# A change to a kernel

A Trainium2 kernel in raw Bass. Each change is traced through the code before it is run; then its result is given, and at the end why.

## The inputs

From the reference program:

~~~python
D_MODEL = 1024
BATCH = 1
SEQ = 1024
DEPTH = 2
DEC_BATCH = 1
DEC_SEQ = 32
PAST_LEN = 512
CHUNK = 64
QBLOCK = 128
HEAD_DIM = 64
ROPE_THETA = 10000.0
EPS = 1e-6
NEG = -1e30
A_HEADS = 4
A_KV_HEADS = 2
A_GROUP = A_HEADS // A_KV_HEADS
WINDOW = 128
B_HEADS = 4
B_SUB = HEAD_DIM // 2
C_HEADS = 4
C_NOPE = 64
C_ROPE = 32
C_QK = C_NOPE + C_ROPE
C_V = 64
C_Q_RANK = 256
C_KV_RANK = 128
M_HEADS = 4
N_MEM = 256
D_FF = 2816
CONV_W = 3
MIX_WIDTH = A_HEADS * HEAD_DIM + B_HEADS * HEAD_DIM + C_HEADS * C_V + M_HEADS * HEAD_DIM
IN_SIZES = (A_HEADS * HEAD_DIM, A_KV_HEADS * HEAD_DIM, A_KV_HEADS * HEAD_DIM,
            2 * B_HEADS * B_SUB, 2 * B_HEADS * B_SUB, B_HEADS * HEAD_DIM,
            C_Q_RANK, C_KV_RANK, C_ROPE, M_HEADS * HEAD_DIM)
IN_COLS = sum(IN_SIZES)
kernel_name = "hybrid_stream_encoder_step"
~~~

The reference program's inputs, by name, type and shape:

~~~text
x_prompt: float32 [1, 1024, 1024]
x_sample: float32 [1, 32, 1024]
cache_a_k: float32 [2, 1, 128, 2, 64]
cache_a_v: float32 [2, 1, 128, 2, 64]
cache_b_k: float32 [2, 1, 512, 8, 32]
cache_b_v: float32 [2, 1, 512, 4, 64]
cache_c_kv: float32 [2, 1, 512, 128]
cache_c_pe: float32 [2, 1, 512, 32]
cache_mem_k: float32 [2, 1, 256, 4, 64]
cache_mem_v: float32 [2, 1, 256, 4, 64]
state_conv: float32 [2, 1, 2, 5632]
mem_prompt: float32 [1, 256, 1024]
norm1_g: float32 [2, 1024]
w_in: float32 [2, 1024, 1952]
a_qn_g: float32 [2, 64]
a_kn_g: float32 [2, 64]
a_sinks: float32 [2, 4]
b_qn_g: float32 [2, 32]
b_kn_g: float32 [2, 32]
b_lambda: float32 [2, 4, 32]
b_subln_g: float32 [2, 64]
c_cq_g: float32 [2, 256]
c_ckv_g: float32 [2, 128]
c_wuq: float32 [2, 256, 384]
c_wukv: float32 [2, 128, 512]
c_qn_g: float32 [2, 96]
c_kn_g: float32 [2, 96]
m_norm_g: float32 [2, 1024]
m_wkv: float32 [2, 1024, 512]
m_qn_g: float32 [2, 64]
m_kn_g: float32 [2, 64]
w_o: float32 [2, 1024, 1024]
norm2_g: float32 [2, 1024]
f_win: float32 [2, 1024, 5632]
f_conv_w: float32 [2, 3, 5632]
f_conv_b: float32 [2, 5632]
f_wout: float32 [2, 2816, 1024]
~~~

## The kernel

This version passes the check below. Parts that the changes do not touch are left out, as marked.

~~~python
import concourse.bass as bass
from concourse import mybir
F32 = mybir.dt.float32
F32R = mybir.dt.float32r
ALU = mybir.AluOpType
ACT = mybir.ActivationFunctionType
AX = mybir.AxisListType
P = 128
DEPTH, D, SEQ, DEC, PAST = 2, 1024, 1024, 32, 512
KC = D // P
T = SEQ + DEC
PT_TILES = SEQ // P
TILES = PT_TILES + 1
# ... lines 14 to 20 left out
NMEM = 256
ROPE_COLS = 144
COL = dict(aq=0, akv=256, bq=512, bk=768, bv=1024, cq=1280, ckv=1536, mq=1696)
PW = 256
def build_program(nc, I, O, consts):
# ... lines 26 to 28 left out
    R_H = R_C + 11520
    R_X = R_H + 2 * KC * T * 4
    R_Q = R_X + KC * T * 4
    R_V = R_Q + KC * T * 4
    R_W = R_V + 13 * 256 * 4
    R_END = 229344
    names = [0]
    class Region:
        def __init__(self, start, end):
            self.at, self.end = start, end
        def take(self, name, shape, dtype=F32):
            n = 4
            for s in shape[1:]:
                n *= s
            names[0] += 1
            t = nc_alloc(f"{name}_{names[0]}", list(shape), dtype, offset=self.at)
# ... lines 45 to 50 stand in the diff
    head_mean_w = rc.take("head_mean_w", [P, P])
# ... lines 52 to 65 left out
    k_st = Region(R_X, R_Q).take("k_st", [P, 8, SEQ], F32R)
# ... lines 67 to 72 left out
    q2_hi = Region(R_Q, R_V).take("q2_hi", [P, 2, T], F32R)
# ... lines 74 to 80 stand in the diff
    R_W2 = R_W + 5120
    ps = nc.alloc_psum_tensor("ps", [P, 8, 512], F32)
    x_spill = nc.dram_tensor("x_spill", [P, KC * T], F32, kind="Internal").ap()
    o_dram = nc.dram_tensor("o_spill", [KC * P, T], F32, kind="Internal").ap()
    o_tok_dram = nc.dram_tensor("o_tok_spill", [T, 512], F32, kind="Internal").ap()
    all_sems = []
    def sem(name):
        all_sems.append(nc.alloc_semaphore(name))
        return all_sems[-1]
    class S:
# ... lines 91 to 94 left out
        small_loaded = sem("small_loaded")
        data_loaded0 = sem("data_loaded0")
        data_loaded1 = sem("data_loaded1")
        out0 = sem("out0")
        out1 = sem("out1")
        out2 = sem("out2")
        out3 = sem("out3")
        hi_done = sem("hi_done")
        lo_done = sem("lo_done")
        z_done = sem("z_done")
        z_copied = sem("z_copied")
        sq_done = sem("sq_done")
# ... lines 107 to 112 stand in the diff
        res_out0 = sem("res_out0")
# ... lines 114 to 118 left out
        s_done = sem("s_done")
        nm_done = sem("nm_done")
        exp_done = sem("exp_done")
# ... lines 122 to 148 left out
        o_copied = sem("o_copied")
# ... lines 150 to 166 left out
    def end_of_block():
        nc.all_engine_barrier(sems_to_clear=sem_range)
    def chain(eng, sem):
        count = [0]
        def link(ins):
            count[0] += 1
            ins.then_inc(sem, 1)
            eng.wait_ge(sem, count[0])
        return link
# ... lines 176 to 184 left out
            def _(pool):
                pool.memset(ident[:, :], 0.0).then_inc(S.pool_step, 1)
                pool.wait_ge(S.pool_step, 1)
                pool.affine_select(out=ident[:, :], in_=ident[:, :], compare_op=ALU.not_equal, fill=1.0, base=0,
                                   pattern=[[-1, P]], channel_multiplier=1).then_inc(S.pool_step, 1)
            @block.sync
            def _(sp):
                sp.dma_start(x_in[:, 0:PT_TILES, :], I["x_prompt"][0].rearrange("(t p) d -> p t d", p=P)).then_inc(S.data_loaded0, 16)
                sp.dma_start(x_in[0:DEC, PT_TILES, :], I["x_sample"][0]).then_inc(S.data_loaded1, 16)
                sp.dma_start(rope[:, 0:PT_TILES, :], consts["rope"].rearrange("(t p) c -> p t c", p=P)).then_inc(S.small_loaded, 16)
                sp.dma_start(rope[0:DEC, PT_TILES, :], consts["rope"][PAST:PAST + DEC, :]).then_inc(S.small_loaded, 16)
                sp.wait_ge(S.small_loaded, 32)
# ... lines 197 to 221 left out
            def _(dve):
                dve.memset(mean_w[:, :], 1.0 / D)
                dve.memset(eps_c[:, :], EPS)
                dve.memset(head_mean_w[:, :], 0.0).then_inc(S.dve_step, 1)
                dve.wait_ge(S.dve_step, 1)
                dve.memset(head_mean_w[0:64, 0:64], 1.0 / HD)
                dve.memset(head_mean_w[64:128, 64:128], 1.0 / HD)
                add_squares(dve, sq)
# ... lines 230 to 240 left out
        def __init__(self, col0, banks, w):
            self.col0, self.banks = col0, banks
            self.root = w.take("root", [P, T])
            self.rinv = w.take("rinv", [P, T])
            self.h = w.take("h", [P, 2, T])
# ... lines 246 to 302 left out
        def sync(self, sp):
            layer, rows = self.layer, self.rows
            cw = I["f_conv_w"][layer].rearrange("j (c p) -> j c p", p=P)
            c2 = 2 * FC
            sp.dma_start(rows[2 * c2:2 * c2 + 8, 0, :], I["norm1_g"][layer].rearrange("(c p) -> c p", p=P)).then_inc(S.par_loaded, 16)
            sp.dma_start(rows[0:c2, 0, :], cw[0]).then_inc(S.par_loaded, 16)
            sp.dma_start(rows[c2:2 * c2, 0, :], cw[1]).then_inc(S.par_loaded, 16)
            sp.dma_start(rows[2 * c2 + 8:2 * c2 + 16, 0, :], I["norm2_g"][layer].rearrange("(c p) -> c p", p=P)).then_inc(S.par_loaded, 16)
            sp.dma_start(rows[2 * c2 + 16:2 * c2 + 24, 0, :], I["m_norm_g"][layer].rearrange("(c p) -> c p", p=P)).then_inc(S.par_loaded, 16)
            sp.dma_start(self.mem[:, :, :], I["mem_prompt"][0].rearrange("(t p) d -> p t d", p=P)).then_inc(S.mem_loaded, 16)
# ... lines 313 to 328 left out
        def sync_end(self, sp):
            sp.wait_ge(S.x_spilled, 16)
# ... lines 331 to 347 left out
        def tensor_rest(self, pe):
            for n in (1, 2):
                self.columns(pe, n)
# ... lines 351 to 405 left out
    class Piece:
        def __init__(self, p):
            self.product, self.zw, self.w_col, self.over_w = p["product"], p["zw"], p["w_col"], p["over_w"]
            self.copies, self.zsw, self.H, self.hd = p["copies"], p["zsw"], p["H"], p["hd"]
            self.rope_half, self.rope_first, self.rope_extra = p["rope_half"], p["rope_first"], p["rope_extra"]
            self.gain, self.cached, self.raw, self.stack, self.to = p["gain"], p["cached"], p["raw"], p["stack"], p["to"]
            self.res_out, self.v_out, self.placed = p["res_out"], p["v_out"], p["placed"]
            self.steps, self.n_el, self.computed, self.nblk, self.bw = p["steps"], p["n_el"], p["computed"], p["nblk"], p["bw"]
            self.gain_t, self.scale = None, p["scale"]
# ... lines 415 to 418 left out
        def splits(self):
            return self.stack in ("hhll", "hlhl")
# ... lines 421 to 431 stand in the diff
        r_n = max([p.n_el * nt for p in normed if p.rope_half for _, nt, _ in p.steps] +
# ... lines 433 to 439 stand in the diff
# ... lines 440 to 445 left out
# ... lines 446 to 455 stand in the diff
# ... lines 456 to 466 left out
        z_i = count(lambda p: p.computed)
# ... lines 468 to 476 left out
        w_pieces = [p for p in pieces if p.w_col is not None]
# ... lines 478 to 480 left out
        for i, p in enumerate(holders):
            if p.w_col is not None:
                if i == 0:
# ... lines 484 to 490 stand in the diff
# ... lines 491 to 516 left out
        def wait_bank(eng, x):
# ... lines 518 to 520 left out
            else:
# ... lines 522 to 530 stand in the diff
                    for kk in range(4):
                        if n:
                            sp.wait_ge(S.lo_done, 4 * (n - 1) + kk + 1)
# ... lines 534 to 545 stand in the diff
                n_v = 0
                for g, (p, s) in enumerate(G):
# ... lines 548 to 563 left out
                    if results_out(g):
                        sp.wait_ge(S.res_done, n_i[g] + 1)
                        for to, src in results_out(g):
                            sp.dma_start(to, src).then_inc(res_sem[n_i[g] % 2], 16)
# ... lines 568 to 571 left out
                for n in range(max(0, len(normed_steps) - 2), len(normed_steps)):
                    if sent(n):
# ... lines 574 to 582 stand in the diff
                    t0, nt, r = p.steps[s]
                    z = z_i[g]
# ... lines 585 to 591 stand in the diff
                                pe.wait_ge(S.data_loaded0, n_late)
                    if p.placed:
                        q, qs = p.placed(s)
# ... lines 595 to 601 stand in the diff
                            for k in range(KC):
                                if s == 0 and j == 0 and k % 2 == 0:
                                    pe.wait_ge(S.lo_done, 4 * w_pieces.index(p) + k // 2 + 1)
                                if norm and g == first_of[id(w_pieces[0])] and j == 0:
                                    norm.wait_low(pe, k)
                                pe.matmul(out, h_hi[:, k, c:c + r], w_hi[:, k, :], start=(k == 0), stop=False)
# ... lines 608 to 613 stand in the diff
# ... lines 614 to 620 left out
                    for n, (j, b, m) in enumerate(turned(g)):
# ... lines 622 to 624 left out
                        for i in range(m):
# ... lines 626 to 638 left out
                            last = pe.transpose(ps[0:p.bw, 4 + x % 4, i * P:i * P + r], src, ident[0:r, 0:r])
# ... lines 640 to 657 stand in the diff
                        act.wait_ge(w_sem[kk], 16 * (n + 1))
# ... lines 659 to 665 stand in the diff
# ... lines 666 to 669 left out
                    act.wait_ge(S.z_done, z_i[g] + 1)
# ... lines 671 to 680 stand in the diff
# ... lines 681 to 685 left out
                    act.wait_ge(S.z_copied, z_i[g] + 1)
# ... lines 687 to 702 left out
                def place(g):
                    p, s = G[g]
# ... lines 705 to 710 stand in the diff
                        if p.after:
                            src, hi, _ = after_views(g)
                            act.copy(hi, src).then_inc(S.tr_copied, 1)
# ... lines 714 to 735 left out
                for g in range(NG):
# ... lines 737 to 742 left out
                    if not early:
                        if g >= 1:
                            place(g - 1)
                        high(g)
# ... lines 747 to 754 stand in the diff
                def split(p):
                    n = w_pieces.index(p)
                    for kk in range(4):
# ... lines 758 to 764 stand in the diff
                    if p.scale is not None:
# ... lines 766 to 803 left out
                def results(g):
# ... lines 805 to 831 left out
                    else:
                        ins = dve.tensor_tensor(rg, ug, gb, ALU.mult)
# ... lines 834 to 856 left out
                for g in range(NG):
# ... lines 858 to 860 left out
                    if g >= 1:
# ... lines 862 to 869 stand in the diff
                for i, g in enumerate(steps):
# ... lines 871 to 879 left out
                    pool.wait_ge(S.z_copied, z_i[g] + 1)
# ... lines 881 to 885 left out
# ... lines 886 to 892 stand in the diff
        return [(zs, bank)]
    def frames(p_out, s_out, layer, pat="h d"):
        def f(t0, nt):
# ... lines 896 to 898 left out
# ... lines 899 to 908 stand in the diff
        es = w.take("es", [P, 2, 4])
        rden = w.take("rden", [P, 4, 4])
        osb = w.take("osb", [P, 4, 2 * P])
        one_head = tok is not None
        NJ = len(jobs)
        pv_jobs = [j for j in range(NJ) if not diff or j % 2 == 1]
        NPV = len(pv_jobs)
# ... lines 916 to 937 left out
        def n_out(p):
            return len(jobs[pv_jobs[p]]["out"])
# ... lines 940 to 950 left out
        o_sem = (S.out0, S.out1, S.out2, S.out3)
# ... lines 952 to 957 left out
        def upto(j, far):
            last = min(j + far, NJ - 1)
# ... lines 960 to 968 stand in the diff
                    if before(j):
                        pe.wait_ge(S.exp_done, before(j))
# ... lines 971 to 1033 left out
                for j in range(NJ + 1):
                    while issued <= (upto(j, 2) if j < NJ else NJ - 1):
# ... lines 1036 to 1049 stand in the diff
                    jb = jobs[j]
                    r, kn, nh = jb["rows"], jb["keys"], len(jb["heads"])
                    dve.wait_ge(S.s_done, j + 1)
# ... lines 1053 to 1109 left out
                for j in range(NJ):
# ... lines 1111 to 1114 left out
                    if p < NPV and pv_jobs[p] == j:
# ... lines 1116 to 1125 stand in the diff
                        pool.wait_ge(S.den_ready, j + 1)
# ... lines 1127 to 1134 stand in the diff
                    act.wait_ge(S.nm_done, j + 1)
                    if j >= 4:
                        if diff and j % 2 == 0:
                            act.wait_ge(S.p_ready, (j - 4) // 2 + 1)
                        else:
                            act.wait_ge(S.pt_done, first_group[sum(1 for q in pv_jobs if q <= j - 4)])
# ... lines 1141 to 1164 left out
                p = 0
# ... lines 1166 to 1171 stand in the diff
                            take_out(act, p - 2)
                        p += 1
# ... lines 1174 to 1202 stand in the diff
                kn = (t + 1) * P if prompt else PAST + DEC
# ... lines 1204 to 1231 left out
    def group_m(layer):
        norm = FirstNorm(layer)
        def mem_product(pe, t, r, out):
            for k in range(KC):
                last = pe.matmul(out, norm.mem_t[:, k, t * P:(t + 1) * P], w_mem[:, k, :], start=(k == 0), stop=(k == KC - 1))
# ... lines 1237 to 1243 stand in the diff
                  res_out=lambda t0, nt, r, rv: [(O["p_mem_k"][layer, 0, t0 * P:(t0 + 1) * P].rearrange("p h d -> p (h d)").unsqueeze(1), rv)],
                  v_out=lambda t0, nt, r: [(O["p_mem_v"][layer, 0, t0 * P:(t0 + 1) * P].rearrange("p h d -> p (h d)"), v_m[:, t0, :])]),
            piece(PAIRS, w_col=COL["mq"], copies=zs_copy, zsw=256, H=4, hd=HD, gain=I["m_qn_g"][layer], scale=HD ** -0.5,
                  stack="after", to=lambda t: (q2_hi, q2_lo, t * P)),
            piece([(0, 1, P), (1, 1, P)], H=4, hd=HD, cached=lambda s: kc[:, s, :],
                  stack="after", to=lambda t: (mk_hi, mk_lo, NMEM + t * P)),
        ], R_W2,
# ... lines 1251 to 1260 stand in the diff
        kc = Region(R_W + 16384, R_END).take("kc", [P, 4, 256])
        def v_tiles(t0, nt):
            a = t0 if t0 < PT_TILES else 12
            return slice(a, a + nt)
        bv = piece(PAIRS, w_col=COL["bv"], copies=lambda t0, nt, r, bank, zs: [(v_big[0:r, v_tiles(t0, nt), :], bank)],
                   v_out=lambda t0, nt, r: [(vo(t0, nt), v_big[0:r, v_tiles(t0, nt), :])])
        bq = piece(PAIRS, w_col=COL["bq"], copies=zs_copy, zsw=256, H=8, hd=32, rope_half=16, gain=I["b_qn_g"][layer],
                   scale=32 ** -0.5, stack="hlhl", to=lambda t: (q_st, 0, t * P))
        bk = piece(PAIRS, w_col=COL["bk"], copies=zs_copy, zsw=256, H=8, hd=32, rope_half=16, gain=I["b_kn_g"][layer],
                   stack="hhll", to=lambda t: (k_st, 0, t * P) if t < PT_TILES else (k_s, 0, PAST),
                   res_out=lambda t0, nt, r, rv: [(ko(t0, nt), rv)])
        cached = piece([(t, 1, P) for t in range(4)], H=8, hd=32, cached=lambda s: kc[:, s, :].rearrange("p (h d) -> p h d", d=32),
                       stack="hhll", to=lambda t: (k_s, 0, t * P))
# ... lines 1274 to 1286 stand in the diff
        def a_v_out(t0, nt, r):
# ... lines 1288 to 1298 left out
        def a_k_out(t0, nt, r, rv):
            if t0 == PT_TILES - 2:
                return [(O["p_a_k"][layer, 0].rearrange("p h d -> p (h d)"), rv[:, 1, :])]
# ... lines 1302 to 1308 stand in the diff
                  copies=lambda t0, nt, r, bank, zs: [(zs, bank[:, :, 0:128]), (v_a[0:r, v_tiles(t0, nt), :], bank[:, :, 128:256])],
                  stack="after", to=lambda t: (ak_hi, ak_lo, t * P if t < PT_TILES else SEQ + P),
# ... lines 1311 to 1322 stand in the diff
        late = Region(R_W2 + 16384 + 1024, R_END)
        w_ukv = late.take("w_ukv", [P, 512])
        lat_in = late.take("lat_in", [P, 4, P])
        cpe_s = late.take("cpe_s", [P, 4, 32])
        end = Region(R_END - 3072, R_END)
# ... lines 1328 to 1338 left out
        ckv = piece(PAIRS, w_col=COL["ckv"], zsw=160, copies=lambda t0, nt, r, bank, zs: [(zs, bank[:, :, 0:160])],
                    H=1, hd=128, rope_extra=True, gain=I["c_ckv_g"][layer], stack="plain", to=lambda t: (ckv_t, None, t * P),
# ... lines 1341 to 1353 left out
        pieces = [
            cq, q_up, ckv,
            keys(SINGLES[:-1], lambda t, r: ckv_t[:, t * P:t * P + r], lambda t, r: cpe_all[0:r, t, :], lambda t: t,
                 lambda s: (ckv, s // 2), lambda t: (k_st[:, 0::2, :], k_st[:, 1::2, :], t * P)),
            lat,
            keys([(t, 1, P) for t in range(4)] + [(4, 1, DEC)],
# ... lines 1360 to 1363 left out
        order = [(cq, s) for s in range(5)]
# ... lines 1365 to 1377 stand in the diff
                last = pe.matmul(ps[:, s0 + b, 0:BAND], lh, rh_[:, b * BAND:(b + 1) * BAND],
# ... lines 1379 to 1390 left out
        w_hi = w.take("w_hi", [P, 3, KC, P], F32R)
        w_lo = w.take("w_lo", [P, 3, KC, P], F32R)
        o_tok = w.take("o_tok", [P, TILES, 512])
        order = [0, 1, 6, 7, 4, 5, 2, 3]
# ... lines 1395 to 1397 left out
        w_sem = (S.w_loaded0, S.w_loaded1)
# ... lines 1399 to 1583 left out
        w_hi = w.take("w_hi", [P, 3, 1024], F32R)
        w_lo = w.take("w_lo", [P, 3, 1024], F32R)
# ... lines 1586 to 1595 left out
        w_sem = (S.w_loaded0, S.w_loaded1)
# ... lines 1597 to 1853 left out
                def multiply(i, j):
                    q = j // 2
                    dve.wait_ge(S.silu_done, 2 * i + q + 1)
                    dve.wait_ge(S.conv_done, 4 * i + j + 1)
                    if not (kind(i) == "first" and q == 0):
                        dve.wait_ge(S.act_lo, 2 * i + q)
                    dve.tensor_tensor(prod[:, 0:SEQ], cv[:, 0, 0:SEQ], cv[:, 1, 0:SEQ], ALU.mult)
                    dve.tensor_tensor(prod[:, SEQ:T], cv[:, 0, SEQ + 2:UPC - 2], cv[:, 1, SEQ + 2:UPC - 2], ALU.mult).then_inc(S.prod_done, 1)
# ... lines 1862 to 1916 left out
    def finish():
        w = Region(R_Q, R_END)
        yo = w.take("yo", [P, 2, D])
        with nc.Block() as block:
# ... lines 1921 to 1932 left out
            def _(act):
                for t in range(TILES):
                    r = tile_rows(t)
                    for g in range(2):
                        n = 2 * t + g
                        act.wait_ge(S.tr_done, n + 1)
                        if t >= 2 and g == 0:
                            act.wait_ge((S.out0, S.out1)[t % 2], 16 * (t // 2))
                        act.copy(yo[0:r, t % 2, g * 512:(g + 1) * 512], ps[0:r, n % 4, :]).then_inc(S.tr_copied, 1)
            @block.sync
            def _(sp):
                for t in range(TILES):
                    r = tile_rows(t)
                    sp.wait_ge(S.tr_copied, 2 * t + 2)
                    dst = O["y_prompt"][0, t * P:(t + 1) * P, :] if t < PT_TILES else O["y_sample"][0]
                    sp.dma_start(dst, yo[0:r, t % 2, :]).then_inc((S.out0, S.out1)[t % 2], 16)
                sp.wait_ge(S.out0, 16 * 5)
                sp.wait_ge(S.out1, 16 * 4)
# ... lines 1951 to 1959 stand in the diff
# ... lines 1960 to 1973 left out
    parts = []
# ... lines 1975 to 1982 left out
def kernel(**inputs):
# ... lines 1984 to 1988 left out
    arrays, ins, outs, consts = {}, {}, {}, {}
    for name in _INS:
        a = _np.ascontiguousarray(inputs[name])
        arrays[f"in_{name}"] = a
        ins[name] = nc.dram_tensor(f"in_{name}", a.shape, _mybir.dt.from_np(a.dtype), kind="ExternalInput").ap()
# ... lines 1994 to 1996 left out
    for name, shape in _OUTS:
        outs[name] = nc.dram_tensor(f"out_{name}", shape, _mybir.dt.float32, kind="ExternalOutput").ap()
# ... lines 1999 to 2001 left out
~~~

## The check

Each version is built for the chip and then run in the instruction-level simulator with its race detector on. The run must end, and the outputs must be finite and agree with the reference within bounds. A version can fail by a data race, a semaphore race, a deadlock, NaN or inf, wrong values, a read of memory that it has not written, or a refusal by the build. The simulator fills memory that was never written with NaN and refuses most reads of bytes that still belong to an earlier tile.

## Change 1, to the kernel above

~~~diff
--- before.py
+++ after.py
@@ -45,6 +45,17 @@
             self.at += (n + 31) // 32 * 32
             assert self.at <= self.end, (name, self.at - self.end)
             return t
+    class Regions:
+        def __init__(self, *regions):
+            self.regions = regions
+        def take(self, name, shape, dtype=F32):
+            n = 4
+            for s in shape[1:]:
+                n *= s
+            for r in self.regions:
+                if r.at + (n + 31) // 32 * 32 <= r.end:
+                    return r.take(name, shape, dtype)
+            raise AssertionError(name)
     rc = Region(R_C, R_H)
     ident = rc.take("ident", [P, P])
     mean_w = rc.take("mean_w", [P, P])
@@ -74,7 +85,9 @@
     q2_lo = Region(R_Q + 8 * T, R_V).take("q2_lo", [P, 2, T], F32R)
     v_big = Region(R_V, R_W).take("v_big", [P, 13, 256])
     sumsq = Region(R_V, R_W).take("sumsq", [P, T])
-    v_am = Region(R_W, R_END).take("v_am", [P, 10 * 128])
+    R_VAM = R_W + 47104
+    R_GAIN = R_VAM + 5120
+    v_am = Region(R_VAM, R_GAIN).take("v_am", [P, 10 * 128])
     v_a = v_am[:, :].rearrange("p (t c) -> p t c", c=128)
     v_m = v_am[:, 0:1024].rearrange("p (t c) -> p t c", c=256)
     ckv_t = Region(R_W, R_END).take("ckv_t", [P, T])
@@ -107,6 +120,8 @@
         ss_done = sem("ss_done")
         rt_done = sem("rt_done")
         dve_step = sem("dve_step")
+        att_step = sem("att_step")
+        loads_done = sem("loads_done")
         fin_done = sem("fin_done")
         tr_low = sem("tr_low")
         res_done = sem("res_done")
@@ -421,11 +436,19 @@
         @property
         def after(self):
             return self.stack in ("after", "after96")
-    def pieces_block(layer, pieces, start, loads=(), late_loads=(), norm=None, order=None, over_results=None, results_size=0):
+    class Stage:
+        def __init__(self, **parts):
+            self.sync, self.tensor, self.scalar = parts["sync"], parts["tensor"], parts["scalar"]
+            self.vector, self.gpsimd, self.hooks = parts["vector"], parts["gpsimd"], parts["hooks"]
+    def pieces_stage(layer, pieces, start, loads=(), late_loads=(), norm=None, order=None, over_results=None, results_size=0,
+                     joint=None, work=None, gains=None):
         w = Region(start, R_END)
         w_hi = w.take("w_hi", [P, KC, PW], F32R)
         w_lo = w.take("w_lo", [P, KC, PW], F32R)
+        w_raw = Region(start + KC * PW * 4, R_END).take("w_raw", [P, KC, PW])
+        w = work or w
         stage = w.take("stage", [P, 4, 2, PW])
+        z_bank = joint["z_bank"] if joint else 0
         normed = [p for p in pieces if p.normed]
         z_n = max(p.zsw * nt for p in normed for _, nt, _ in p.steps)
         e_n = max(p.n_el * nt for p in normed for _, nt, _ in p.steps)
@@ -433,7 +456,7 @@
                   [64])
         h_n = max(p.H * nt for p in normed for _, nt, _ in p.steps)
         s_n = max([p.nblk * p.bw * nt for p in pieces if p.splits for _, nt, _ in p.steps] + [0])
-        results_end = w.at + results_size
+        results_end = w.at + results_size if results_size else 0
         zs = w.take("zs", [P, 2, z_n])
         sq = w.take("sq", [P, e_n])
         u = w.take("u", [P, e_n])
@@ -446,10 +469,11 @@
         ss = w.take("ss", [P, 2, h_n])
         rt = w.take("rt", [P, 2, h_n])
         ri = w.take("ri", [P, h_n])
-        w.at = max(w.at, results_end)
+        if results_size:
+            w.at = max(w.at, results_end)
         spl = w.take("spl", [P, s_n], F32R) if s_n else None
         for p in normed:
-            p.gain_t = w.take("gain", [P, p.hd])
+            p.gain_t = (gains or w).take("gain", [P, p.hd])
         G = order or [(p, s) for p in pieces for s in range(len(p.steps))]
         NG = len(G)
         at = {(id(p), s): g for g, (p, s) in enumerate(G)}
@@ -484,7 +508,8 @@
                     start_split = p
                 else:
                     split_after[last_of[id(holders[i - 1])]] = p
-        n_small = 16 * (len(normed) + len(loads))
+        n_small = 16 * len(normed)
+        n_loads = 16 * len(loads)
         res_sem = (S.res_out0, S.res_out1)
         w_sem = (S.w_loaded0, S.w_loaded1, S.w_loaded2, S.w_loaded3)
         def results_out(g):
@@ -522,9 +547,22 @@
                 eng.wait_ge(S.tr_copied, x + 1)
         def sent(n):
             return 16 * sum(len(results_out(normed_steps[q])) for q in range(n % 2, n + 1, 2))
-        with nc.Block() as block:
-            @block.sync
-            def _(sp):
+        def first_weights(sp):
+            wv = I["w_in"][layer].rearrange("(k p) n -> p k n", p=P)[:, :, w_pieces[0].w_col:w_pieces[0].w_col + PW]
+            for kk in range(4):
+                sp.dma_start(w_raw[:, 2 * kk:2 * kk + 2, :], wv[:, 2 * kk:2 * kk + 2, :]).then_inc(w_sem[kk], 16)
+        def first_gains(sp):
+            for p in normed:
+                sp.dma_start(p.gain_t[:, :], p.gain.partition_broadcast(P)).then_inc(S.small_loaded, 16)
+        def first_high(act, kk):
+            act.wait_ge(w_sem[kk], 16)
+            act.copy(w_hi[:, 2 * kk:2 * kk + 2, :], w_raw[:, 2 * kk:2 * kk + 2, :]).then_inc(S.hi_done, 1)
+        def first_low(dve, kk):
+            dve.wait_ge(S.hi_done, kk + 1)
+            dve.tensor_tensor(w_lo[:, 2 * kk:2 * kk + 2, :], w_raw[:, 2 * kk:2 * kk + 2, :],
+                              w_hi[:, 2 * kk:2 * kk + 2, :].bitcast(F32), ALU.subtract).then_inc(S.lo_done, 1)
+        if True:
+            def sync(sp):
                 def load_weights(p):
                     n = w_pieces.index(p)
                     wv = I["w_in"][layer].rearrange("(k p) n -> p k n", p=P)[:, :, p.w_col:p.w_col + PW]
@@ -534,12 +572,10 @@
                         sp.dma_start(stage[:, kk, :, :], wv[:, 2 * kk:2 * kk + 2, :]).then_inc(w_sem[kk], 16)
                 if norm:
                     norm.sync(sp)
-                if not norm:
-                    load_weights(w_pieces[0])
-                for p in normed:
-                    sp.dma_start(p.gain_t[:, :], p.gain.partition_broadcast(P)).then_inc(S.small_loaded, 16)
+                if not joint:
+                    first_gains(sp)
                 for to, src in loads:
-                    sp.dma_start(to, src).then_inc(S.small_loaded, 16)
+                    sp.dma_start(to, src).then_inc(S.loads_done, 16)
                 if norm:
                     load_weights(w_pieces[0])
                     norm.sync_rest(sp)
@@ -574,9 +610,10 @@
                         sp.wait_ge(res_sem[n % 2], sent(n))
                 if n_small:
                     sp.wait_ge(S.small_loaded, n_small)
-            @block.tensor
-            def _(pe):
-                def multiply(g):
+                if n_loads:
+                    sp.wait_ge(S.loads_done, n_loads)
+            if True:
+                def multiply(pe, g):
                     p, s = G[g]
                     if not p.computed:
                         return
@@ -585,7 +622,7 @@
                     if z >= 2:
                         pe.wait_ge(S.z_copied, z - 1)
                     if p.w_col is None and s == 0:
-                        pe.wait_ge(S.small_loaded, n_small)
+                        pe.wait_ge(S.loads_done, n_loads)
                         if late_loads:
                             n_late = 16 * len(late_loads)
                             if g > first_of[id(w_pieces[-1])]:
@@ -595,7 +632,7 @@
                         pe.wait_ge(S.tr_copied, tr_n[at[id(q), qs] + 1])
                     for j in range(nt):
                         c = (t0 + j) * P
-                        out = ps[0:r, z % 2, j * p.zw:(j + 1) * p.zw]
+                        out = ps[0:r, z_bank + z % 2, j * p.zw:(j + 1) * p.zw]
                         if p.w_col is None:
                             last = p.product(pe, t0 + j, r, out)
                         else:
@@ -608,6 +645,7 @@
                                 pe.matmul(out, h_hi[:, k, c:c + r], w_lo[:, k, :], start=False, stop=False)
                                 last = pe.matmul(out, h_lo[:, k, c:c + r], w_hi[:, k, :], start=False, stop=(k == KC - 1))
                     last.then_inc(S.z_done, 1)
+            def tensor(pe):
                 def turn(g):
                     p, s = G[g]
                     t0, nt, r = p.steps[s]
@@ -640,18 +678,20 @@
                         last.then_inc(S.tr_done, 1)
                 if norm:
                     norm.tensor(pe)
-                for g in range(min(2, NG)):
-                    multiply(g)
-                    if norm and g == 0:
-                        norm.tensor_rest(pe)
+                if not joint:
+                    for g in range(2):
+                        multiply(pe, g)
+                        if norm and g == 0:
+                            norm.tensor_rest(pe)
                 for g in range(NG):
                     if g + 2 < NG:
-                        multiply(g + 2)
+                        multiply(pe, g + 2)
                     if norm and g == 0:
                         pe.wait_ge(S.cols_copied, 3)
+                    if joint and g == 0:
+                        pe.wait_ge(S.o_copied, joint["outs"])
                     turn(g)
-            @block.scalar
-            def _(act):
+            def scalar(act):
                 def split(p):
                     n = w_pieces.index(p)
                     for kk in range(4):
@@ -659,7 +699,7 @@
                         act.copy(w_hi[:, 2 * kk:2 * kk + 2, :], stage[:, kk, :, :]).then_inc(S.hi_done, 1)
                 if norm:
                     norm.scalar(act)
-                if start_split is not None:
+                if start_split is not None and not joint:
                     split(start_split)
                 def take(g):
                     p, s = G[g]
@@ -671,10 +711,10 @@
                     if p.normed and n >= 2:
                         act.wait_ge(S.res_done, n - 1)
                     if p.v_out is None and p.cached is None and s == 0 and p.w_col is None:
-                        act.wait_ge(S.small_loaded, n_small)
+                        act.wait_ge(S.loads_done, n_loads)
                         if late_loads and g > first_of[id(w_pieces[-1])]:
                             act.wait_ge(S.data_loaded0, 16 * len(late_loads))
-                    bank = ps[0:r, z_i[g] % 2, 0:nt * p.zw].rearrange("p (t c) -> p t c", c=p.zw)
+                    bank = ps[0:r, z_bank + z_i[g] % 2, 0:nt * p.zw].rearrange("p (t c) -> p t c", c=p.zw)
                     zv = zs[0:r, n % 2, 0:nt * p.zsw].rearrange("p (t c) -> p t c", c=p.zsw) if p.normed else None
                     for to, src in p.copies(t0, nt, r, bank, zv):
                         last = act.copy(to, src)
@@ -705,6 +745,9 @@
                     t0, nt, r = p.steps[s]
                     if norm and g == 0:
                         act.wait_ge(S.x_spilled, 16)
+                    if joint and g == 0:
+                        for q in range(4):
+                            act.wait_ge(joint["o_sem"][q], joint["sent"][q])
                     for n, (j, b, m) in enumerate(turned(g)):
                         x = tr_n[g] + n
                         act.wait_ge(S.tr_done, x + 1)
@@ -747,8 +790,7 @@
                     if g + 1 < NG:
                         root(g + 1)
                 place(NG - 1)
-            @block.vector
-            def _(dve):
+            def vector(dve):
                 link = chain(dve, S.dve_step)
                 if norm:
                     norm.vector(dve)
@@ -758,7 +800,7 @@
                         dve.wait_ge(S.hi_done, 4 * n + kk + 1)
                         dve.tensor_tensor(w_lo[:, 2 * kk:2 * kk + 2, :], stage[:, kk, :, :],
                                           w_hi[:, 2 * kk:2 * kk + 2, :].bitcast(F32), ALU.subtract).then_inc(S.lo_done, 1)
-                if start_split is not None:
+                if start_split is not None and not joint:
                     split(start_split)
                 dve.wait_ge(S.small_loaded, n_small)
                 for p in normed:
@@ -862,8 +904,7 @@
                         low_turned(g - 1)
                     low(g)
                 low_turned(NG - 1)
-            @block.gpsimd
-            def _(pool):
+            def gpsimd(pool):
                 if norm:
                     norm.pool_low(pool)
                 steps = [g for g in range(NG) if G[g][0].rope_first]
@@ -886,7 +927,8 @@
                     pool.tensor_tensor(b[:, :, 16:32], x1, sin, ALU.mult).then_inc(S.pool_step, 1)
                     pool.wait_ge(S.pool_step, i + 1)
                     pool.tensor_tensor(z[:, :, p.hd - 32:p.hd], a, b, ALU.add).then_inc(S.pre_rotated, 1)
-        end_of_block()
+        return Stage(sync=sync, tensor=tensor, scalar=scalar, vector=vector, gpsimd=gpsimd,
+                     hooks=dict(weights=first_weights, gains=first_gains, high=first_high, low=first_low, multiply=multiply))
     PAIRS = [(2 * i, 2, P) for i in range(4)] + [(PT_TILES, 1, DEC)]
     SINGLES = [(t, 1, P) for t in range(PT_TILES)] + [(PT_TILES, 1, DEC)]
     def zs_copy(t0, nt, r, bank, zs):
@@ -899,10 +941,10 @@
             o = s_out[layer, 0]
             return (o.rearrange(f"p {pat} -> p ({pat})") if pat != "c" else o).unsqueeze(1)
         return f
-    def attention_block(jobs, v_of, products, nk, start, pt_start=None, sinks=False, diff=False, tok=None):
-        w = Region(start, R_END)
-        prob = w.take("prob", [P, 4, 1024])
-        pt = (w if pt_start is None else Region(pt_start, R_END)).take("pt", [P, 2, 9, P])
+    def attention_stage(jobs, v_of, products, nk, w, prob_at=None, pt_at=None, sinks=False, diff=False, tok=None, tiles=range(TILES),
+                        nxt=None, at=3):
+        prob = (prob_at or w).take("prob", [P, 4, 1024])
+        pt = (pt_at or w).take("pt", [P, 2, 9, P])
         mx = w.take("mx", [P, 4])
         nm = w.take("nm", [P, 4, 4])
         rsum = w.take("rsum", [P, 4, 4])
@@ -960,9 +1002,12 @@
             if last + 1 < NJ and all(short(i) for i in range(j, last + 2)):
                 return last + 1
             return last
-        with nc.Block() as block:
-            @block.tensor
-            def _(pe):
+        if one_head:
+            sent = [16 * len(range(q, TILES, 4)) for q in range(4)]
+        else:
+            sent = [16 * sum(n_out(x) for x in range(q, NPV, 4)) for q in range(4)]
+        if True:
+            def tensor(pe):
                 def scores(j):
                     jb = jobs[j]
                     r, q0, k0, kn = jb["rows"], jb["q_col"], jb["k_col"], jb["keys"]
@@ -1036,14 +1081,18 @@
                         scores(issued)
                         issued += 1
                     if p < NPV and pv_jobs[p] == j - 1:
+                        if nxt and p == NPV - 1:
+                            pe.wait_ge(S.exp_done, NJ - 1)
+                            nxt.hooks["multiply"](pe, 0)
                         turn(p)
                         if p >= 1:
                             values(p - 1)
                         p += 1
+                if nxt:
+                    nxt.hooks["multiply"](pe, 1)
                 values(NPV - 1)
-            @block.vector
-            def _(dve):
-                link = chain(dve, S.dve_step)
+            def vector(dve):
+                link = chain(dve, S.att_step)
                 def slot(j):
                     return ps[0:jobs[j]["rows"], banks(j)[0]:banks(j)[-1] + 1, :].rearrange("p a b -> p (a b)")
                 def maximum(j):
@@ -1116,10 +1165,11 @@
                         p += 1
                         if p >= 4:
                             out_copy(p - 4)
+                    if nxt and 0 <= j - at < 4:
+                        nxt.hooks["low"](dve, j - at)
                 for q in range(max(0, NPV - 3), NPV):
                     out_copy(q)
-            @block.gpsimd
-            def _(pool):
+            def gpsimd(pool):
                 for j in range(NJ):
                     r, kn, nh = jobs[j]["rows"], jobs[j]["keys"], len(jobs[j]["heads"])
                     if nh > 1:
@@ -1127,8 +1177,7 @@
                         v = prob[0:r, j % 4, :].rearrange("p (h c) -> p h c", c=256)[:, :, 0:kn]
                         pool.tensor_tensor(v, v, rden[0:r, j % 2, 0:nh].unsqueeze(2).broadcast_to([r, nh, kn]),
                                            ALU.mult).then_inc(S.p_ready, 1)
-            @block.scalar
-            def _(act):
+            def scalar(act):
                 def exponent(j):
                     jb = jobs[j]
                     r, kn, nh = jb["rows"], jb["keys"], len(jb["heads"])
@@ -1166,6 +1215,8 @@
                 for j in range(NJ + 1):
                     if j + 1 < NJ:
                         exponent(j + 1)
+                    if nxt and 0 <= j - at < 4:
+                        nxt.hooks["high"](act, j - at)
                     if p < NPV and pv_jobs[p] == j - 1:
                         turned_copy(p)
                         if diff and p >= 2:
@@ -1174,29 +1225,80 @@
                 if diff:
                     for q in (NPV - 2, NPV - 1):
                         take_out(act, q)
-            @block.sync
-            def _(sp):
+            def sync(sp):
+                if nxt:
+                    nxt.hooks["gains"](sp)
+                    if one_head:
+                        sp.wait_ge(S.s_done, 8)
+                    nxt.hooks["weights"](sp)
                 if one_head:
-                    for t in range(TILES):
+                    for n, t in enumerate(tiles):
                         r = tile_rows(t)
-                        sp.wait_ge(S.o_copied, 4 * t + 4)
-                        sp.dma_start(o_tok_dram[t * P:t * P + r, tok:tok + 256], osb[0:r, t % 4, :]).then_inc(o_sem[t % 4], 16)
-                    for q in range(4):
-                        sp.wait_ge(o_sem[q], 16 * len(range(q, TILES, 4)))
+                        sp.wait_ge(S.o_copied, 4 * n + 4)
+                        sp.dma_start(o_tok_dram[t * P:t * P + r, tok:tok + 256], osb[0:r, n % 4, :]).then_inc(o_sem[n % 4], 16)
                     return
                 for p in range(NPV):
                     jb = jobs[pv_jobs[p]]
                     sp.wait_ge(S.o_copied, p + 1)
                     for (row, nrow, col, ncol, src) in jb["out"]:
                         sp.dma_start(o_dram[row:row + nrow, col:col + ncol], src(osb[:, p % 4, :])).then_inc(o_sem[p % 4], 16)
-                for q in range(min(4, NPV)):
-                    sp.wait_ge(o_sem[q], 16 * sum(n_out(x) for x in range(q, NPV, 4)))
+            def sync_end(sp):
+                for q in range(4):
+                    sp.wait_ge(o_sem[q], sent[q])
+        return Stage(sync=sync, tensor=tensor, scalar=scalar, vector=vector, gpsimd=gpsimd, hooks=dict(sync_end=sync_end))
+    def one_stage(st):
+        with nc.Block() as block:
+            @block.sync
+            def _(sp):
+                st.sync(sp)
+                if "sync_end" in st.hooks:
+                    st.hooks["sync_end"](sp)
+            @block.tensor
+            def _(pe):
+                st.tensor(pe)
+            @block.scalar
+            def _(act):
+                st.scalar(act)
+            @block.vector
+            def _(dve):
+                st.vector(dve)
+            @block.gpsimd
+            def _(pool):
+                st.gpsimd(pool)
         end_of_block()
+    def joint_stages(att, nxt):
+        with nc.Block() as block:
+            @block.sync
+            def _(sp):
+                att.sync(sp)
+                nxt.sync(sp)
+                att.hooks["sync_end"](sp)
+            @block.tensor
+            def _(pe):
+                att.tensor(pe)
+                nxt.tensor(pe)
+            @block.scalar
+            def _(act):
+                att.scalar(act)
+                nxt.scalar(act)
+            @block.vector
+            def _(dve):
+                att.vector(dve)
+                nxt.vector(dve)
+            @block.gpsimd
+            def _(pool):
+                att.gpsimd(pool)
+                nxt.gpsimd(pool)
+        end_of_block()
+    def joint_of(n_outs, z_bank, sent):
+        return dict(outs=n_outs, z_bank=z_bank, sent=sent, o_sem=(S.out0, S.out1, S.out2, S.out3))
+    FOUR_HEADS = joint_of(TILES, 2, [16 * 2 * len(range(q, TILES, 4)) for q in range(4)])
+    ONE_HEAD = joint_of(4 * TILES, 0, [16 * len(range(q, TILES, 4)) for q in range(4)])
     lower = slice(0, 64)
     upper = slice(64, P)
-    def single_jobs(n_heads, v_head, k_s):
+    def single_jobs(n_heads, v_head, k_s, tiles=range(TILES)):
         out = []
-        for t in range(TILES):
+        for t in tiles:
             for h in range(n_heads):
                 prompt = t < PT_TILES
                 r = tile_rows(t)
@@ -1237,7 +1339,7 @@
             return last
         w_mem = Region(R_W2, R_END).take("w_mem", [P, KC, 512])
         kc = Region(R_W2 + 16384, R_END).take("kc", [P, 2, 256])
-        pieces_block(layer, [
+        one_stage(pieces_stage(layer, [
             piece([(0, 1, P), (1, 1, P)], product=mem_product, over_w=True, zw=512, zsw=256, H=4, hd=HD,
                   copies=lambda t0, nt, r, bank, zs: [(zs, bank[:, :, 0:256]), (v_m[:, t0:t0 + 1, :], bank[:, :, 256:512])],
                   gain=I["m_kn_g"][layer], stack="after", to=lambda t: (mk_hi, mk_lo, t * P),
@@ -1251,10 +1353,13 @@
             loads=[(w_mem[:, :, :], I["m_wkv"][layer].rearrange("(k p) n -> p k n", p=P)),
                    (v_m[:, 2:4, :], I["cache_mem_v"][layer, 0].rearrange("(t p) h d -> p t (h d)", p=P))],
             late_loads=[(kc[:, :, :], I["cache_mem_k"][layer, 0].rearrange("(t p) h d -> p t (h d)", p=P))],
-            norm=norm)
-        attention_block(quad_jobs(768, "m"), lambda kt: v_m[:, kt, :],
-                        lambda h: [(h, 2 * h), (h, 2 * h + 1)], P, R_W2)
-    def group_b(layer):
+            norm=norm))
+    def four_head_room():
+        return dict(w=Region(R_Q + 16 * T, R_V), prob_at=Region(R_X + 9472, R_Q))
+    def attention_m(nxt):
+        return attention_stage(quad_jobs(768, "m"), lambda kt: v_m[:, kt, :],
+                               lambda h: [(h, 2 * h), (h, 2 * h + 1)], P, nxt=nxt, **four_head_room())
+    def pieces_b(layer):
         vo = frames(O["p_b_v"], O["s_b_v"], layer)
         ko = frames(O["p_b_k"], O["s_b_k"], layer)
         k_s = Region(R_W + 24576, R_END).take("k_s", [P, 8, PAST + DEC], F32R)
@@ -1274,13 +1379,19 @@
         order = [(p, s) for p in (bq, bk) for s in range(5)]
         for s in range(4):
             order += [(bv, s), (cached, s)]
-        pieces_block(layer, [bq, bk, bv, cached], R_W, order=order + [(bv, 4)], over_results=k_s, results_size=17408,
+        return pieces_stage(layer, [bq, bk, bv, cached], R_W, order=order + [(bv, 4)], over_results=k_s, results_size=17408,
+                     joint=FOUR_HEADS, gains=Region(R_GAIN, R_END),
                      loads=[(v_big[:, 8:12, :], I["cache_b_v"][layer, 0].rearrange("(t p) h d -> p t (h d)", p=P))],
                      late_loads=[(kc[:, :, :], I["cache_b_k"][layer, 0].rearrange("(t p) h d -> p t (h d)", p=P))])
-        attention_block(single_jobs(8, lambda h: h // 2, k_s), lambda kt: v_big[:, kt, :],
-                        lambda h: [(h, h)], P, R_W, pt_start=R_W + 24576 + 17408, diff=True, tok=0)
-    def group_a(layer):
-        kc = Region(R_W2 + 16384, R_END).take("kc", [P, P])
+    def attention_b(nxt):
+        k_s = Region(R_W + 24576, R_END).take("k_s", [P, 8, PAST + DEC], F32R)
+        tiles = [PT_TILES] + list(range(PT_TILES))
+        return attention_stage(single_jobs(8, lambda h: h // 2, k_s, tiles), lambda kt: v_big[:, kt, :],
+                               lambda h: [(h, h)], P, Region(R_W, R_W + 20992), pt_at=Region(R_W + 41984, R_END), diff=True, tok=0,
+                               tiles=tiles, nxt=nxt, at=16)
+    def pieces_a(layer):
+        room = Regions(Region(R_W, R_W + 16384), Region(R_W + 20992, R_W + 24064), Region(R_W + 40960, R_VAM))
+        kc = Region(R_W + 24064, R_W + 24576).take("kc", [P, P])
         def v_tiles(t0, nt):
             a = t0 if t0 < PT_TILES else 9
             return slice(a, a + nt)
@@ -1302,7 +1413,7 @@
             if t0 == PT_TILES:
                 return [(O["s_a_k"][layer, 0, P - DEC:P].rearrange("p h d -> p (h d)"), rv[:, 0, :])]
             return []
-        pieces_block(layer, [
+        return pieces_stage(layer, [
             piece(PAIRS, w_col=COL["aq"], copies=aq_copies, zsw=256, H=4, hd=HD, rope_half=32, gain=I["a_qn_g"][layer], scale=HD ** -0.5,
                   stack="after", to=lambda t: (q2_hi, q2_lo, t * P)),
             piece(PAIRS, w_col=COL["akv"], zsw=128, H=2, hd=HD, rope_half=32, gain=I["a_kn_g"][layer],
@@ -1311,12 +1422,13 @@
                   res_out=a_k_out, v_out=a_v_out),
             piece([(0, 1, P)], H=2, hd=HD, cached=lambda s: kc[:, :],
                   stack="after", to=lambda t: (ak_hi, ak_lo, SEQ)),
-        ], R_W2,
+        ], R_W + 24576, joint=ONE_HEAD, work=room, gains=Region(R_GAIN, R_END),
             loads=[(v_a[:, 8, :], I["cache_a_v"][layer, 0].rearrange("p h d -> p (h d)"))],
             late_loads=[(kc[:, :], I["cache_a_k"][layer, 0].rearrange("p h d -> p (h d)"))])
-        attention_block(quad_jobs(0, "a"), lambda kt: v_a[:, kt, :],
-                        lambda h: [(h, 2 * (h // 2)), (h, 2 * (h // 2) + 1)], P, R_W2, sinks=True)
-    def group_c(layer):
+    def attention_a(nxt):
+        return attention_stage(quad_jobs(0, "a"), lambda kt: v_a[:, kt, :],
+                               lambda h: [(h, 2 * (h // 2)), (h, 2 * (h // 2) + 1)], P, sinks=True, nxt=nxt, **four_head_room())
+    def pieces_c(layer):
         co = frames(O["p_c_kv"], O["s_c_kv"], layer, "c")
         po = frames(O["p_c_pe"], O["s_c_pe"], layer, "c")
         k_s = Region(R_W2, R_END).take("k_s", [P, 8, PAST + DEC], F32R)
@@ -1365,13 +1477,16 @@
         for s in range(5):
             order += [(q_up, 2 * s), (ckv, s)] + ([(q_up, 2 * s + 1)] if s < 4 else [])
         order += [(p, s) for p in pieces[3:] for s in range(len(p.steps))]
-        pieces_block(layer, pieces, R_W2, order=order,
+        return pieces_stage(layer, pieces, R_W2, order=order, joint=FOUR_HEADS,
             loads=[(w_uq[:, :, :], I["c_wuq"][layer].rearrange("(k p) n -> p k n", p=P))],
             late_loads=[(w_ukv[:, :], I["c_wukv"][layer]),
                         (lat_in[:, :, :], I["cache_c_kv"][layer, 0].rearrange("(t p) c -> p t c", p=P)),
                         (cpe_s[:, :, :], I["cache_c_pe"][layer, 0].rearrange("(t p) c -> p t c", p=P))])
-        attention_block(single_jobs(4, lambda h: h, k_s), lambda kt: v_big[:, kt, :],
-                        lambda h: [(2 * h, 2 * h), (2 * h, 2 * h + 1), (2 * h + 1, 2 * h)], 96, R_W2 + 17408, tok=256)
+    def attention_c():
+        k_s = Region(R_W2, R_END).take("k_s", [P, 8, PAST + DEC], F32R)
+        return attention_stage(single_jobs(4, lambda h: h, k_s), lambda kt: v_big[:, kt, :],
+                               lambda h: [(2 * h, 2 * h), (2 * h, 2 * h + 1), (2 * h + 1, 2 * h)], 96,
+                               Region(R_W2 + 17408, R_END), tok=256)
     def dense(pe, wh, wl, kidx, first_k, last_k, rhs_hi, rhs_lo, s0):
         for n, (lh, rh_) in enumerate(((wh, rhs_hi), (wh, rhs_lo), (wl, rhs_hi))):
             for b in range(BANDS):
@@ -1951,9 +2066,13 @@
     setup()
     with nc.Fori(0, DEPTH) as layer:
         group_m(layer)
-        group_b(layer)
-        group_a(layer)
-        group_c(layer)
+        b = pieces_b(layer)
+        joint_stages(attention_m(b), b)
+        a = pieces_a(layer)
+        joint_stages(attention_b(a), a)
+        c = pieces_c(layer)
+        joint_stages(attention_a(c), c)
+        one_stage(attention_c())
         w_o_block(layer)
         ffn_block(layer)
     finish()
~~~

### Trace

1. The hunks, in order.
- `Regions` takes each buffer from the first of several ranges with room.
- `v_am` moves from R_W to R_VAM = R_W+47104, 5120 bytes; R_GAIN = R_W+52224.
- New semaphores are `att_step` and `loads_done`.
- `pieces_block` becomes `pieces_stage`, with `joint`, `work`, `gains`, `w_raw` and `z_bank`.
- Hooks load and split the first weights and run the first two multiplies.
- Attention becomes a stage with `nxt`, `at` and `tiles`. B runs the decode tile first.
- Pairs (m,b), (b,a) and (a,c) each share one block.
- Attention m and a move prob to R_X+9472, and the rest to R_Q+16T.

2. Does attention m fit its new places? prob takes 4·1024·4 = 16384 bytes, so R_X+9472 to R_X+25856, below 33792. The keys of group a cover SEQ+P+DEC = 1184 columns; if they are one high and one low row set (their allocation is left out), they take 2·1184·4 = 9472, ending where prob begins. The second range has 33792−16896 = 16896 bytes. pt takes 2·9·128·4 = 9216, osb 4096, and the visible small tiles a few hundred. q2 ends at R_Q+16T. These fit, apart from any small tile left out.

3. First weights of b in block m: `w_hi` R_W..+8192, and `w_raw` at +8192, which is `w_lo`. Attention m reads v_m at 47104..51200 and nothing below. `first_high` waits `w_sem[kk]` ≥ 16. `first_low` waits `hi_done` ≥ kk+1, then writes `w_lo` over `w_raw` with equal element positions and strides. The high copy has already read `w_raw`. PE waits `lo_done` ≥ k//2+1. Ordered.

4. Can the hooks deadlock? With at=3 and NJ=9, ACT and DVE place them at j = 3..6. SP starts the loads before its output loop, so no wait there depends on PE's last turn. For b, at=16 and NJ=72 place them at j = 16..19, and SP first waits `s_done` ≥ 8. Scores of jobs 0..7 do not need the hooks. No cycle.

5. Why 8? Weights of a lie at R_W+24576..40960, over k_s at 24576..41984. Only the decode tile's scores read k_s. With `tiles = [8,0..7]` these are jobs 0..7, eight heads, and `s_done` = 8 comes after all of them. The high copy follows those loads. The overlay is protected.

6. Does the new tile order break output slots? SP uses `osb[..., n % 4]` and waits `o_copied` ≥ 4n+4. The line that writes osb is left out. A writer indexed by p//4 agrees; one indexed by tile number would not. Bank assignment and `before(j)` are also left out; nothing printed shows them tied to ascending tiles.

7. PSUM: is the next z bank free? PE waits `exp_done` ≥ NJ−1 before `multiply(pe, 0)`, at j = NJ, when every score is issued. If wide slots alternate between banks 0,1 and 2,3, quad job 8 has 0,1 and job 7 has 2,3; z_bank=2 is free once eight exponents are done. For b, job 71 has 2,3 and job 70 has 0,1; z_bank=0 is free at 71. The constants agree with that layout, though `banks` is not printed. `multiply(pe, 1)` takes the second bank of the same pair.

8. Banks 4..7: piece transposes use `4 + x % 4`. PE first waits `o_copied` ≥ 9, or 36 for b (4·9). NPV is 9 for quads and 72/2 = 36 for b. All output reads have finished by then. multiply(2) before it stays in the z bank and waits `z_copied` ≥ 1. ACT reaches take(0) after its attention code, whose last waits are for PE work already issued. No cycle.

9. SBUF reuse at b→a. stage 8192 + zs 4096 + sq 2048 + u 2048 = 16384 fills the first range, over prob. SP loads stage only after `att.sync` has seen all 36 `o_copied`. ACT writes zs only after copying the last transposes, which had read prob. DVE writes later buffers after `z_copied`, behind ACT's `take_out` of the last values, so pt at 41984..51200 is dead. osb ends near 20736 by the visible sum, below 20992. osb is not reused at once.

10. q_st over m's pt and osb: ACT's place(0) waits all four `o_sem` at `sent`. Those are 16·2·3 = 96 for q=0 and 64 for the others, given two outputs per quad. That full count covers every DMA of the semaphore, so the stores have landed.

11. b's `spl` starts at 41984. With 8 blocks of 128 and nt=2 it would take 8192, reaching 50176, over v_m. It is written after `z_copied` and DVE's result. DVE's last `out_copy` of attention m comes before that on the same queue and waits on PE's values, so v_m is dead. b's gains are loaded early but sit at R_GAIN, beyond v_m. The `v_a[:, 8, :]` load lands at 51200, just after pt.

12. c's gains come from `w` and are loaded during attention a. Do they reach v_a at 47104? After stage, 5120+24576 = 29696; zs, sq and u give 37888. The middle takes are left out. Group a's e_n is also 512, and everything of its kind fits in 3072+6144 = 9216 with its wide rope buffers; 37888+9216 = 47104. c has no `rope_half` piece visible, so its middle is probably smaller, and about 2.6 KiB of gains follow. This total cannot be formed. The same sum puts group m's work buffers below v_am. FirstNorm's memory is only partly printed.

13. c's w_uq seems to be in the top 3072 bytes, over v_am; it is loaded in `nxt.sync`, after all `o_copied`. v_a is dead.

14. Semaphores: attention chains on `att_step`, pieces on `dve_step`, so counts do not mix. `small_loaded` now counts gains only and `loads_done` the loads; product waits and SP's end use the new one. hi_done and lo_done get their first four from hooks, and `start_split ... and not joint` stops a second split. The next weights still wait 16(n+1). `sync_end` waits outputs before the barrier.

15. R_GAIN room depends on R_C, which is left out. With R_C = 16384 it is 229344−176384−52224 = 736, and a's two gains take 512. They fit.

16. No printed line gives a certain fault. The riskiest access is the early c gain load beside v_a, bounded only by step 12; the overlay of a's weights on k_s is closed by `sp.wait_ge(S.s_done, 8)`. The forecast is a pass, with residual risk in unseen bank and osb indexing.

Verdict before the run: it passes the check (chance of passing: 74 in 100).

### Result

The version read memory that it had not written, or went out of bounds.

~~~text
RuntimeError: Attempt to read data for sbuf tensor k_s_105_3243 (id: 110) accessed memory that's potentially conflicting with
  - k_s_63_1159 (line 44, 
~~~

## Trying a fix

The message says a read through k_s_105_3243 met bytes it holds as k_s_63_1159. The counter in `take` supplies 105 and 63; 3243, 1159 and id 110 likely come from the allocator. Line 44 belongs to k_s_63_1159, and the text is cut there. The change split group b: `pieces_b` takes one k_s and its pieces write it, then `attention_b` takes a second at the same R_W + 24576 and its decode scores read that one. Formerly both used one tensor. Decode jobs run first in attention b, before group c, so this is likely the reported pair. `pieces_c` and `attention_c` repeat the slip at R_W2. A repair needs one tensor per group, shared by writer and reader. Taking both beside R_W2, in the enclosing function, leaves every signature alone.

~~~diff
--- before.py
+++ after.py
@@ -93,4 +93,6 @@
     ckv_t = Region(R_W, R_END).take("ckv_t", [P, T])
     R_W2 = R_W + 5120
+    k_s_b = Region(R_W + 24576, R_END).take("k_s", [P, 8, PAST + DEC], F32R)
+    k_s_c = Region(R_W2, R_END).take("k_s", [P, 8, PAST + DEC], F32R)
     ps = nc.alloc_psum_tensor("ps", [P, 8, 512], F32)
     x_spill = nc.dram_tensor("x_spill", [P, KC * T], F32, kind="Internal").ap()
@@ -1363,5 +1365,5 @@
         vo = frames(O["p_b_v"], O["s_b_v"], layer)
         ko = frames(O["p_b_k"], O["s_b_k"], layer)
-        k_s = Region(R_W + 24576, R_END).take("k_s", [P, 8, PAST + DEC], F32R)
+        k_s = k_s_b
         kc = Region(R_W + 16384, R_END).take("kc", [P, 4, 256])
         def v_tiles(t0, nt):
@@ -1385,5 +1387,5 @@
                      late_loads=[(kc[:, :, :], I["cache_b_k"][layer, 0].rearrange("(t p) h d -> p t (h d)", p=P))])
     def attention_b(nxt):
-        k_s = Region(R_W + 24576, R_END).take("k_s", [P, 8, PAST + DEC], F32R)
+        k_s = k_s_b
         tiles = [PT_TILES] + list(range(PT_TILES))
         return attention_stage(single_jobs(8, lambda h: h // 2, k_s, tiles), lambda kt: v_big[:, kt, :],
@@ -1432,5 +1434,5 @@
         co = frames(O["p_c_kv"], O["s_c_kv"], layer, "c")
         po = frames(O["p_c_pe"], O["s_c_pe"], layer, "c")
-        k_s = Region(R_W2, R_END).take("k_s", [P, 8, PAST + DEC], F32R)
+        k_s = k_s_c
         late = Region(R_W2 + 16384 + 1024, R_END)
         w_ukv = late.take("w_ukv", [P, 512])
@@ -1484,5 +1486,5 @@
                         (cpe_s[:, :, :], I["cache_c_pe"][layer, 0].rearrange("(t p) c -> p t c", p=P))])
     def attention_c():
-        k_s = Region(R_W2, R_END).take("k_s", [P, 8, PAST + DEC], F32R)
+        k_s = k_s_c
         return attention_stage(single_jobs(4, lambda h: h, k_s), lambda kt: v_big[:, kt, :],
                                lambda h: [(2 * h, 2 * h), (2 * h, 2 * h + 1), (2 * h + 1, 2 * h)], 96,
~~~

Each decode key buffer is now written and read through one tensor, in b and in c, so the reported conflict goes. Addresses, sizes and semaphore counts stay: 17408 bytes at R_W + 24576 and at R_W2. The early allocation resembles k_st and adds no wait. The remaining risk is a second fault after attention b's first scores, such as osb order, the bank handover or group c's early gains beside v_a. A pass is more likely than not. Chance of passing: 77 in 100.

The patched version passed the check.

The run confirms that sharing one tensor per group between writer and reader clears the refused read. The patch only quiets the check: by the printed diff the program does the same work, with addresses and waits unchanged. It gives up no overlap or part of the change. The message showed one pair, and no run tested the group c hunks alone, so they are not proven necessary. The patched version was not run on a chip.

## Why change 1 failed

The deciding rule is the check's own: most reads of bytes that still belong to an earlier tile are refused, this one included. For this checker, another `take` makes another tensor even where address, shape and dtype are equal. Before the change, `group_b` took `k_s` once and passed it both to the pieces and to `single_jobs`. `end_of_block()` separates the writes from attention b, so this fault alone would not harm a chip (not run there).

On a chip. Only the checker objects to this; by the code and the pages no harm to the result on a chip follows (not run).

The trace in hindsight. Step 5 treated `k_s` as one tensor ("Only the decode tile's scores read k_s") and checked only when a's weights may overwrite it. It did not ask under which handle those scores read. The question needed only printed lines: the `take` that the diff adds to `attention_b`, the same line in `pieces_b`, and `names[0] += 1` in `take`. The same question applies to `attention_c`, where no step asked it.

Step 16 therefore errs: "No printed line gives a certain fault" is false, and the riskiest access that it names is the c gains.

The counts in steps 2, 4, 5, 10 and 11 hold on recount. Step 3's overlay of `w_raw` and `w_lo` is no instance of the fault: each is written under its own name before it is read. That overlay stays in the patched version, which passed.

To carry over. When one function is split into a writing stage and a reading stage, check that both use the same allocated tensor. A second take at the same address is a new tile to this checker, and most reads of it before writing through it are refused even when the bytes are right.
